# A change to a kernel

A Trainium2 kernel in raw Bass. Each change is traced through the code before it is run; then its result is given, and at the end why.

## The inputs

From the reference program:

~~~python
D_MODEL = 1024
BATCH = 1
SEQ = 1024
DEPTH = 1
DEC_BATCH = 8
DEC_SEQ = 1
PAST_LEN = 2048
PAGE_SIZE = 128
HEAD_DIM = 64
DIL_GROUPS = ((128, 1), (512, 4), (2048, 16))
N_GROUPS = 3
HEADS_PER_GROUP = 4
N_DIL_HEADS = N_GROUPS * HEADS_PER_GROUP
DIL_WIDTH = N_DIL_HEADS * HEAD_DIM
DIL_OUT = HEADS_PER_GROUP * HEAD_DIM
BLOCK = 128
POOL_WINDOWS = (2, 4, 8, 16)
POOL_GROUP = 128
POOL_WIDTH = POOL_GROUP * len(POOL_WINDOWS)
POOL_STATE = max(POOL_WINDOWS) - 1
MEM_LEN = 256
MEM_HEADS = 4
MEM_HEAD_DIM = 128
MEM_WIDTH = MEM_HEADS * MEM_HEAD_DIM
N_BUCKETS = 32
MAX_DISTANCE = 2048
D_FF = 2816
N_BRANCH = 3
IN_COLS = 3 * DIL_WIDTH + POOL_WIDTH + MEM_WIDTH + N_BRANCH * D_MODEL
EPS = 1e-6
NEG_INF = -1e30
kernel_name = "hybrid_dilated_pool_memory_decoder_step"
_drawn_inputs = setup_inputs
def setup_inputs(seed: int = 0) -> dict:
    key = jax.random.key(seed)
    ks = iter(jax.random.split(key, 40))
    f32 = jnp.float32
    def nrm(shape, scale):
        return jax.random.normal(next(ks), shape, f32) * scale
    def gain(shape):
        return 1.0 + nrm(shape, 0.1)
    D = D_MODEL
    inp = {}
    inp["x_prompt"] = nrm((BATCH, SEQ, D), 1.0)
    inp["x_sample"] = nrm((DEC_BATCH, DEC_SEQ, D), 1.0)
    for g, (win, dil) in enumerate(DIL_GROUPS):
        inp["cache_win%d_kv" % g] = nrm((DEPTH, DEC_BATCH, min(win, PAST_LEN), 2, HEADS_PER_GROUP, HEAD_DIM), 1.0)
    inp["state_pool"] = nrm((DEPTH, DEC_BATCH, POOL_STATE, POOL_WIDTH), 1.0)
    inp["cache_mem_kv"] = nrm((DEPTH, DEC_BATCH, MEM_LEN, 2, MEM_HEADS, MEM_HEAD_DIM), 1.0)
    inp["mem_prompt"] = nrm((BATCH, MEM_LEN, D), 1.0)
    inp["rel_bias"] = nrm((N_BUCKETS, N_DIL_HEADS), 0.5)
    inp["g_ffn1"] = gain((DEPTH, D))
    inp["w1_gate"] = nrm((DEPTH, D, D_FF), D ** -0.5)
    inp["w1_up"] = nrm((DEPTH, D, D_FF), D ** -0.5)
    inp["w1_down"] = nrm((DEPTH, D_FF, D), D_FF ** -0.5)
    inp["g_mix"] = gain((DEPTH, D))
    inp["w_in"] = nrm((DEPTH, D, IN_COLS), D ** -0.5)
    inp["w_pool"] = nrm((DEPTH, len(POOL_WINDOWS), POOL_GROUP, POOL_GROUP), POOL_GROUP ** -0.5)
    inp["pool_scale"] = gain((DEPTH, POOL_WIDTH))
    inp["g_mem"] = gain((DEPTH, D))
    inp["w_mem_kv"] = nrm((DEPTH, D, 2 * MEM_WIDTH), D ** -0.5)
    inp["w_oa"] = nrm((DEPTH, DIL_OUT, D), DIL_OUT ** -0.5)
    inp["w_ob"] = nrm((DEPTH, POOL_WIDTH, D), POOL_WIDTH ** -0.5)
    inp["w_oc"] = nrm((DEPTH, MEM_WIDTH, D), MEM_WIDTH ** -0.5)
    inp["w_out"] = nrm((DEPTH, D, D), D ** -0.5)
    inp["g_ffn2"] = gain((DEPTH, D))
    inp["w2_gate"] = nrm((DEPTH, D, D_FF), D ** -0.5)
    inp["w2_up"] = nrm((DEPTH, D, D_FF), D ** -0.5)
    inp["w2_down"] = nrm((DEPTH, D_FF, D), D_FF ** -0.5)
    inp["g_final"] = gain((D,))
    return inp
def setup_inputs(seed=0):
    import zlib
    import numpy as np
    out = dict(_drawn_inputs(seed))
    spreads = {}
    factors = {}
    for name, (base, spread) in spreads.items():
        noise = np.random.default_rng([zlib.crc32(name.encode()), seed]).standard_normal(out[name].shape)
        drawn = base * np.exp(spread * noise) if base else spread * noise
        out[name] = __import__('jax').numpy.asarray(drawn.astype(out[name].dtype))
    for name, factor in factors.items():
        out[name] = (out[name] * factor).astype(out[name].dtype)
    return out
~~~

## The kernel

This version passes the check below. Parts that the changes do not touch are left out, as marked.

~~~python
from contextlib import ExitStack
import math
import numpy as np
import concourse.bass as bass
from concourse import mybir
F32 = mybir.dt.float32
F32R = mybir.dt.float32r
ALU = mybir.AluOpType
ACT = mybir.ActivationFunctionType
AX_X = mybir.AxisListType.X
P = 128
D = 1024
SEQ = 1024
NS = 8
# ... lines 15 to 19 left out
TB = SEQ // P
# ... lines 21 to 25 left out
class Count:
    def __init__(self, eng, sem, base=0):
        self.eng, self.sem, self.base, self.n = eng, sem, base, 0
    def then_wait(self, ins):
        self.n += 1
        ins.then_inc(self.sem, 1)
# ... lines 32 to 37 left out
class Stage:
# ... lines 39 to 46 left out
    def sem(self, name):
        sem = self.nc.alloc_semaphore(f"{self.name}_{name}")
        SEMS.append(sem)
        return sem
# ... lines 51 to 56 left out
class Stream:
# ... lines 58 to 65 left out
    def load(self, sp, n, w, col, i=None):
        if not isinstance(n, int) or n > 0:
            sp.wait_ge(self.split, 2 * n)
        first = col if i is None else col(i)
        sp.dma_start(self.raw[:, :, :], w[:, :, bass.ds(first, 2 * P)]).then_inc(self.arrived, 16)
# ... lines 71 to 96 left out
def load_tokens(nc, m, i, gains, first):
    with Stage(nc, "load") as st:
# ... lines 99 to 129 left out
        def _(sp):
            sp.dma_start(m.ident[:, :], i["const_ident"]).then_inc(small_in, 16)
# ... lines 132 to 140 left out
            sp.dma_start(m.stream.raw[:, :, :], first).then_inc(m.raw_in, 16)
# ... lines 142 to 144 left out
        def _(pe):
# ... lines 146 to 182 left out
        def _(act):
# ... lines 184 to 204 left out
        def _(dve):
# ... lines 206 to 270 left out
    def __init__(self, st, m, which, banks, sq=None, ssum=None):
# ... lines 272 to 314 left out
FRESH = (1, 2, 5, 3)
# ... lines 316 to 329 left out
        self.space = ExitStack()
# ... lines 331 to 429 left out
    def gpsimd(self, gp, j):
        gp.wait_ge(self.combined, 3 * j + 1)
        gp.wait_ge(self.gained_act, 2 * K2 * (j + 1))
        self.difference(gp, 7, 3, 7, j, self.combined_gp)
# ... lines 434 to 460 left out
    def gpsimd(self, gp, q):
        self.arrived(gp, q)
        if q:
            gp.wait_ge(self.ready, len(ORDER) * q)
        gp.tensor_tensor(self.sum(0), self.block(1, 0), self.block(1, 1), ALU.add).then_inc(self.made, 1)
        gp.tensor_tensor(self.sum(2), self.block(0, 0), self.block(1, 0), ALU.subtract).then_inc(self.made, 1)
        gp.wait_ge(self.made, 4 * q + 1)
        gp.tensor_tensor(self.sum(1), self.sum(0), self.block(0, 0), ALU.subtract).then_inc(self.made, 1)
        gp.wait_ge(self.made, 4 * q + 3)
        gp.tensor_tensor(self.sum(3), self.block(0, 1), self.sum(1), ALU.subtract).then_inc(self.made, 1)
# ... lines 471 to 484 left out
class Down:
# ... lines 486 to 498 left out
    def wait_step(self, engine, s):
        c, f = divmod(s, FT)
# ... lines 501 to 504 left out
    def load(self, sp, s):
        c, f = divmod(s, FT)
# ... lines 507 to 530 left out
    def tensor(self, pe, s, taken):
        c, f = divmod(s, FT)
# ... lines 533 to 545 left out
    def add(self, dve, n):
        c, o = divmod(n, KD)
# ... lines 548 to 550 left out
def ffn(nc, m, name, which, w_gate, w_up, w_down, rest, next_norm, then):
    with Stage(nc, name) as st:
# ... lines 553 to 581 left out
        def _(sp):
            def store(i, j):
                sp.wait_ge(taken, TAKES * (group(2 * i + 1, j) + 1))
                for row in range(2):
                    out = hid_out[:, 2 * i + row, :].rearrange("p (n c) -> p n c", n=2)[:, :, j * QW:(j + 1) * QW]
                    sp.dma_start(out, hid[:, j, 2 * row:2 * row + 2, :]).then_inc(hid_stored[j], 16)
            for q in range(SIDES):
                if q + 1 < SIDES:
                    lefts.load(sp, q + 1)
                elif then is not None:
                    sp.wait_ge(lefts.ready, ALL * SIDES)
                    stream.load(sp, stream.base, *then)
                if q % 2:
                    store(q // 2, 0)
# ... lines 596 to 599 left out
                    store(q // 2, 1)
# ... lines 601 to 603 left out
        def _(pe):
            def one(q, j, n):
# ... lines 606 to 617 left out
                for k in range(K2):
                    first, last = k == 0 and p in FRESH, k == K2 - 1
                    pe.matmul(out, w_h[:, k, :], a_h[:, k, :], start=first, stop=False, skip_group_check=True)
# ... lines 621 to 636 left out
        def _(act):
# ... lines 638 to 676 left out
            def normed(n):
                c, o = divmod(n, KD)
# ... lines 679 to 682 left out
            for s in range(2, DOWN_STEPS):
                c, f = divmod(s, FT)
                down.scalar(act, s)
                if then is not None and s in (6, 8):
# ... lines 687 to 694 left out
        def _(dve):
# ... lines 696 to 699 left out
            def take(q, j, n):
                g = group(q, j)
                i, up = divmod(q, 2)
# ... lines 703 to 750 left out
            for s in range(2, DOWN_STEPS):
                c, f = divmod(s, FT)
                down.vector(dve, s)
                if then is not None and s in (6, 8):
# ... lines 755 to 768 left out
        def _(gp):
# ... lines 770 to 796 left out
def final(nc, m, g_final, y_prompt, y_sample):
    BLOCKS = TB + 1
    with Stage(nc, "final") as st:
# ... lines 800 to 818 left out
        def _(pe):
            for b in range(BLOCKS):
                if b >= 4:
                    pe.wait_ge(normed, b - 3)
                for k in range(KD):
                    last = pe.transpose(m.ps[rows(b), 2 * (b % 4) + k // 4, (k % 4) * P:(k % 4 + 1) * P],
                                        m.x[:, k, b * P:min((b + 1) * P, T)], m.ident[:, :])
                last.then_inc(turned, 1)
        @block.scalar
        def _(act):
# ... lines 829 to 841 left out
        def _(dve):
# ... lines 843 to 857 left out
        def _(sp):
# ... lines 859 to 867 left out
HG = 4
DH = 64
GW = HG * DH
# ... lines 871 to 873 left out
MH = 4
MEM = 256
MEM_W = MH * P
Z_COL = 3 * QKV
QM_COL = Z_COL + POOL_W
GATE_COL = QM_COL + MEM_W
NEG = -1e30
REACH = 128
RES = GW + 2 * HG
class Product:
    def __init__(self, st, m, w, cols, pairs, then, banks=2 * NCH):
        self.banks = banks
        self.m, self.w, self.cols, self.pairs, self.then = m, w, cols, pairs, then
# ... lines 887 to 889 left out
    def load(self, sp):
        self.m.stream.load_all(sp, self.pairs, self.w, self.cols, self.then)
    def tensor_pair(self, pe, i, ready=None, after=None, rest=None, before=None):
        stream = self.m.stream
        for n in range(2 * NCH):
            t, c = divmod(n, NCH)
# ... lines 896 to 922 left out
    def vector_pair(self, dve, i, take, after=None, before=None, more=True):
        for n in range(2 * NCH):
            t, c = divmod(n, NCH)
# ... lines 926 to 969 left out
    def tile(self, *shape):
        n = math.prod(shape)
        flat = self.tensor[:, self.at:self.at + n]
        self.at += n
        assert self.at <= self.size
        if len(shape) == 1:
            return flat
        if len(shape) == 2:
            return flat.rearrange("p (a b) -> p a b", a=shape[0])
        return flat.rearrange("p (a b c) -> p a b c", a=shape[0], b=shape[1])
FRONT_COLS = ([QM_COL + i * (2 * P) for i in range(MH // 2)] +
# ... lines 981 to 983 left out
PAIR_G = [MH // 2 + 3 * g for g in range(NG + 1)]
BESIDE_SIZE = 9220
# ... lines 986 to 988 left out
def front(nc, m, i, o, w_in, then, rest):
    with Stage(nc, "front") as st:
        beside = st.sbuf("beside", [P, BESIDE_SIZE])
        first, second, third = (Space(beside, BESIDE_SIZE) for _ in range(3))
        outer = Space(m.outer, OUTER_SIZE)
        q, kt, v = outer.tile(MH, T), outer.tile(MH, MEM), outer.tile(MEM // P, MEM_W)
# ... lines 995 to 997 left out
        keys = MemoryKeys(st, m, first, i["mem_prompt"], i["w_mem_kv"], o["new_mem_kv_prompt"], kt, v)
        jobs = MemoryJobs(st, m, second, keys, q, kt, v, i["cache_mem_kv"])
        tiles = AttentionTiles(third)
        groups = []
        for g in range(NG):
            groups.append(Attention(st, m, g, qkv[g], tiles, o[f"new_win{g}_kv_prompt"], jobs,
                                    groups[-1] if groups else None))
        pairs = len(FRONT_COLS)
        main = Product(st, m, w_in, None, pairs, then, banks=NCH)
        block = st.block()
        def take(dve, i, t, c, src):
# ... lines 1009 to 1013 left out
            g, part = divmod(i - PAIR_G[0], 3)
            return take_group(dve, m, g, part, t, c, qkv[g], src)
        def takes_start(dve, n):
            if n == UNITS * PAIR_G[0]:
                dve.wait_ge(keys.x_stored, 16)
            if n == UNITS * PAIR_G[1]:
                dve.wait_ge(jobs.prompt.stored, 16 * TB)
# ... lines 1021 to 1023 left out
        def _(sp):
            for n in range(1, pairs):
                m.stream.load(sp, main.base + n, w_in, FRONT_COLS[n])
            m.stream.load(sp, main.base + pairs, *then)
        @block.tensor
        def _(pe):
            def sides(u):
                if u < U_JOBS:
                    keys.tensor(pe, u)
                if u >= U_JOBS:
                    jobs.tensor(pe, u - U_JOBS)
                for g in range(NG):
                    if u >= U_GROUP[g]:
                        groups[g].tensor(pe, u - U_GROUP[g])
# ... lines 1038 to 1040 left out
        def _(act):
            rest.scalar(act)
            for n in range(pairs):
                for t in range(2):
                    for c in range(NCH):
                        u = n * UNITS + t * NCH + c
                        if u < U_JOBS:
                            keys.scalar(act, u)
                        if u >= U_JOBS:
                            jobs.scalar(act, u - U_JOBS)
                        for g in range(NG):
                            if u >= U_GROUP[g]:
                                groups[g].scalar(act, u - U_GROUP[g])
                    main.scalar_next(act, n, t)
        @block.vector
        def _(dve):
            def sides(u):
                if u < U_JOBS:
                    keys.vector(dve, u)
                if u >= U_JOBS:
                    jobs.vector(dve, u - U_JOBS)
                for g in range(NG):
                    if u >= U_GROUP[g]:
                        groups[g].vector(dve, u - U_GROUP[g])
                takes_start(dve, u)
            main.vector_start(dve)
            rest.vector(dve)
            rest.vector_inverts(dve, range(NCH))
            for n in range(pairs):
                main.vector_pair(dve, n, take, before=lambda u: sides(n * UNITS + u))
        @block.gpsimd
        def _(gp):
            keys.gpsimd(gp)
            groups[0].load_bias(gp)
            jobs.gpsimd(gp)
            for g in range(NG):
                groups[g].gpsimd(gp, groups[g + 1] if g + 1 < NG else None)
            for g in range(NG):
                groups[g].stores_over(gp)
        main.close()
def take_group(dve, m, g, part, t, c, qkv, src):
    dil = GROUPS[g][1]
    n_l = (min(CHUNKS[c][0] + CHUNKS[c][1], SEQ) - CHUNKS[c][0]) // dil
    l0 = CHUNKS[c][0] // dil
    if c == NCH - 1:
        dve.tensor_tensor(m.s_qkv[:, part * (2 * NG) + (2 * g + t), :], src[:, SEQ - CHUNKS[c][0]:], m.rstd[:, SEQ:T],
# ... lines 1087 to 1101 left out
class Attention:
    RING = 3
    RESULTS = 4
    def __init__(self, st, m, g, qkv, tiles, new_kv, jobs, prev):
        self.m, self.g, self.qkv, self.jobs, self.prev = m, g, qkv, jobs, prev
# ... lines 1107 to 1109 left out
        self.pace = 2 if any(own for _, own in self.blocks) else 1
# ... lines 1111 to 1119 left out
        self.scored = st.sem(f"g{g}_scored")
# ... lines 1121 to 1127 left out
        self.weighed = st.sem(f"g{g}_weighed")
# ... lines 1129 to 1136 left out
    def store(self, gp, dram, b, first, tile, stored):
        rows = P // self.parts
        for part in range(self.parts):
            r, l0 = divmod(b * P + part * rows, self.length)
            dst = dram.rearrange("(l r) c -> r l c", r=self.dil)[r, l0 - first:l0 - first + rows, :]
            gp.dma_start(dst, tile[part * rows:(part + 1) * rows, :]).then_inc(stored, 16)
    def load_bias(self, gp):
        if self.prev:
            gp.wait_ge(self.prev.bias_ready, 1)
        for i, h in enumerate(self.head_at):
            row = self.m.bias_rows[self.g, self.g * HG + h, :]
            gp.dma_start(self.bias_raw[:, i, :], bass.AP(row.tensor, row.offset, [[1, P], [1, 2 * P]])
                         ).then_inc(self.bias_in, 16)
    def gpsimd(self, gp, then):
        for b in range(TB):
            if b == 3 and then:
                then.load_bias(gp)
            if self.keeps[b]:
                gp.wait_ge(self.kv_taken, b + 1)
                self.store(gp, self.kv_out, b, self.kept, self.kv[:, b % self.RING, :], self.kv_stored[b % self.RING])
            if b >= 1:
                self.store_result(gp, b - 1)
        self.store_result(gp, TB - 1)
    def store_result(self, gp, b):
        gp.wait_ge(self.res_taken, b + 1)
        self.store(gp, self.m.group_out[:, self.g, :], b, 0, self.res[:, b % self.RESULTS, :],
                   self.res_stored[b % self.RESULTS])
    def turn_keys(self, pe, b):
# ... lines 1165 to 1170 left out
        for i in range(4):
            last = pe.transpose(self.m.ps[:, self.kv_bank, i * P:(i + 1) * P], self.qkv[:, 2 + i, b * P:(b + 1) * P],
                                self.m.ident[:, :])
        last.then_inc(self.kv_turned, 1)
    def prompt_over(self, pe):
# ... lines 1176 to 1180 left out
        else:
            self.jobs.over(pe)
    def scores(self, pe, b):
# ... lines 1184 to 1191 left out
        last.then_inc(self.scored, 1)
    def turn(self, pe, b):
# ... lines 1194 to 1197 left out
        for kb in range(0 if self.blocks[b][1] else 1, 2):
            for i in range(HG):
                last = pe.transpose(self.m.ps[:, 5 + kb, i * P:(i + 1) * P], self.prob[:, i, kb * P:(kb + 1) * P],
                                    self.m.ident[:, :])
        last.then_inc(self.p_turned, 1)
    def weigh(self, pe, b):
        pe.wait_ge(self.p_taken_act, b + 1)
        pe.wait_ge(self.p_taken_dve, b + 1)
        pe.wait_ge(self.kv_taken, min(b + self.pace, TB))
        if b >= 1:
            pe.wait_ge(self.res_taken, b)
        first = 0 if self.blocks[b][1] else 1
        for i, h in enumerate(self.head_at):
            for kb in range(first, 2):
                last = pe.matmul(self.m.ps[:, 7, h * DH:(h + 1) * DH], self.turned[:, kb, i, :],
                                 self.kv[:, (b - 1 + kb) % self.RING, GW + h * DH:GW + (h + 1) * DH],
                                 start=kb == first, stop=kb == 1)
        last.then_inc(self.weighed, 1)
    def tensor(self, pe, u):
        weighed, turned, scored = self.at(u)
        if weighed is not None:
            self.weigh(pe, weighed)
        if turned is not None:
            self.turn(pe, turned)
        if scored is not None:
            self.turn_keys(pe, scored)
            self.scores(pe, scored)
    def at(self, u):
        if self.pace == 2:
            j, odd = divmod(u, 2)
# ... lines 1228 to 1231 left out
    def scalar(self, act, u):
        _, turned, scored = self.at(u)
        if turned is not None:
            act.wait_ge(self.p_turned, turned + 1)
            if turned >= 1:
                act.wait_ge(self.weighed, turned)
            act.activation(self.turned[:, 1, :, :], self.m.ps[:, 6, :].rearrange("p (i q) -> p i q", i=HG),
                           ACT.Copy).then_inc(self.p_taken_act, 1)
        if scored is not None:
            self.copy_keys(act, scored)
            act.wait_ge(self.negated, scored + 1)
            if scored >= 1:
                act.wait_ge(self.p_turned, scored)
            w = self.seen(scored)
            for i in range(HG):
                act.activation(self.prob[:, i, w], self.logit[:, i, w], ACT.Exp, bias=self.neg[:, i:i + 1],
                               accum_out=self.res[:, scored % self.RESULTS, GW + i:GW + i + 1]).then_inc(self.exped, 1)
# ... lines 1249 to 1259 left out
    def copy_keys(self, act, b):
# ... lines 1261 to 1263 left out
        before = b - self.RING
        if before >= 0:
            act.wait_ge(self.weighed, before + self.pace)
# ... lines 1267 to 1270 left out
    def vector(self, dve, u):
        weighed, turned, scored = self.at(u)
        if u == 0:
            self.set_bias(dve)
        if weighed is not None:
            dve.wait_ge(self.weighed, weighed + 1)
            dve.tensor_copy(self.res[:, weighed % self.RESULTS, 0:GW], self.m.ps[:, 7, 0:GW]).then_inc(self.res_taken, 1)
        if turned is not None:
            dve.wait_ge(self.p_turned, turned + 1)
            if turned >= 1:
                dve.wait_ge(self.weighed, turned)
# ... lines 1282 to 1286 left out
        if scored is not None:
            self.soft(dve, scored)
# ... lines 1289 to 1295 left out
    def soft(self, dve, b):
        w = self.seen(b)
        dve.wait_ge(self.scored, b + 1)
# ... lines 1299 to 1312 left out
class MemoryKeys:
    MT = MEM // P
    U_NORM, U_TURN, PRODUCTS, U_KT = 2, 4, (6, 7, 10, 11), 9
    def __init__(self, st, m, space, mem_prompt, w_mem_kv, new_mem_kv, kt, v):
# ... lines 1317 to 1320 left out
        self.tok = space.tile(self.MT, D)
        self.k = space.tile(self.MT, MEM_W)
        self.turned_m = space.tile(KD, MEM)
        self.stat = space.tile(2, self.MT)
# ... lines 1325 to 1341 left out
    def gpsimd(self, gp):
        gp.wait_ge(self.m.bias_stored, 16)
        gp.dma_start(self.tok[:, :, :], self.mem_prompt.rearrange("a (t p) d -> p (a t) d", p=P)).then_inc(self.tok_in, 16)
        gp.dma_start(self.w[:, :, :], self.w_v[:, :, 0:D // 2]).then_inc(self.w_arrived, 16)
        gp.wait_ge(self.done, self.MT)
        gp.dma_start(self.w[:, :, :], self.w_v[:, :, D // 2:D]).then_inc(self.w_arrived, 16)
        gp.dma_start(self.m.x_kept, self.m.x[:, :, :]).then_inc(self.x_stored, 16)
        gp.wait_ge(self.taken, self.MT)
        gp.dma_start(self.out[:, :, 0:MEM_W], self.k[:, :, :]).then_inc(self.stored, 16)
        gp.wait_ge(self.taken, 2 * self.MT)
        gp.dma_start(self.out[:, :, MEM_W:], self.v[:, :, :]).then_inc(self.stored, 16)
        gp.wait_ge(self.stored, 32)
        gp.wait_ge(self.x_stored, 16)
    def scalar(self, act, u):
        if u == self.U_NORM:
            act.wait_ge(self.tok_in, 16)
            for t in range(self.MT):
# ... lines 1359 to 1362 left out
        if u == self.U_TURN:
            act.wait_ge(self.squared, self.MT)
# ... lines 1365 to 1372 left out
    def vector(self, dve, u):
        if u == self.U_NORM:
            dve.wait_ge(self.squared, self.MT)
            dve.tensor_scalar(self.stat[:, 1, :], self.stat[:, 0, :], 1.0 / D, EPS, ALU.mult, ALU.add).then_inc(self.shifted, 1)
        if u == self.U_NORM + 1:
# ... lines 1378 to 1380 left out
            for t in range(self.MT):
                dve.tensor_scalar(self.tok[:, t, :], self.tok[:, t, :], self.stat[:, 0, t:t + 1], None,
                                  ALU.mult).then_inc(self.normed, 1)
        if u - 1 in self.PRODUCTS:
            n = self.PRODUCTS.index(u - 1)
            half, t = divmod(n, self.MT)
            dve.wait_ge(self.done, n + 1)
            dve.tensor_copy((self.v if half else self.k)[:, t, :], self.m.ps[:, self.product_bank(n), :]).then_inc(self.taken, 1)
    def tensor(self, pe, u):
        m = self.m
        if u == self.U_TURN:
            pe.wait_ge(self.normed, self.MT)
            for k in range(KD):
                for t in range(self.MT):
                    last = pe.transpose(m.ps[:, 3 + k // 2, (k % 2) * MEM + t * P:(k % 2) * MEM + (t + 1) * P],
                                        self.tok[:, t, k * P:(k + 1) * P], m.ident[:, :])
                if k % 2:
                    last.then_inc(self.turned, 1)
        if u in self.PRODUCTS:
            n = self.PRODUCTS.index(u)
            half, t = divmod(n, self.MT)
# ... lines 1402 to 1407 left out
        if u == self.U_KT:
            pe.wait_ge(self.taken, self.MT)
            for h in range(MH):
                for t in range(self.MT):
                    last = pe.transpose(m.ps[:, 6 + h // 2, (h % 2) * MEM + t * P:(h % 2) * MEM + (t + 1) * P],
                                        self.k[:, t, h * P:(h + 1) * P], m.ident[:, :])
            last.then_inc(self.kt_done, 1)
    def over(self, pe):
        pe.wait_ge(self.taken, 2 * self.MT)
        pe.wait_ge(self.kt_taken, 1)
class MemoryAttention:
    MT = MEM // P
    HALVES = 2 * TB
    def __init__(self, st, m, space, keys, q, kt, v):
        self.m, self.keys, self.q, self.kt, self.v, self.scale = m, keys, q, kt, v, P ** -0.5
        self.prob = space.tile(2, MEM)
        self.turned = space.tile(self.MT, 2, P)
        self.scored = st.sem("m_scored")
# ... lines 1426 to 1432 left out
        self.weighed = st.sem("m_weighed")
# ... lines 1434 to 1439 left out
    def tensor(self, pe, u):
        if 0 <= u - 2 < self.HALVES:
            self.weigh(pe, u - 2)
        if 0 <= u - 1 < self.HALVES:
            self.turn(pe, u - 1)
        if u < self.HALVES:
            self.scores(pe, u)
    def scores(self, pe, n):
        if n == 0:
            self.keys.over(pe)
# ... lines 1450 to 1454 left out
        last.then_inc(self.scored, 1)
    def turn(self, pe, n):
# ... lines 1457 to 1459 left out
        for t in range(self.MT):
            for e in range(2):
                last = pe.transpose(self.m.ps[:, 5, (2 * t + e) * P:(2 * t + e + 1) * P],
                                    self.prob[:, e, t * P:(t + 1) * P], self.m.ident[:, :])
        last.then_inc(self.p_turned, 1)
    def weigh(self, pe, n):
        pe.wait_ge(self.p_taken, n + 1)
        if n >= 1:
            pe.wait_ge(self.res_taken, n)
        for e, h in enumerate(self.heads(n)):
            for t in range(self.MT):
                last = pe.matmul(self.m.ps[:, 6, e * P:(e + 1) * P], self.v[:, t, h * P:(h + 1) * P],
                                 self.turned[:, t, e, :], start=t == 0, stop=t == self.MT - 1)
        last.then_inc(self.weighed, 1)
    def scalar(self, act, u):
        if 0 <= u - 2 < self.HALVES:
            n = u - 2
            act.wait_ge(self.weighed, n + 1)
            act.activation(self.q[:, 2 * (n % 2):2 * (n % 2) + 2, self.queries(n)],
                           self.m.ps[:, 6, 0:2 * P].rearrange("p (e q) -> p e q", e=2), ACT.Copy).then_inc(self.res_taken, 1)
        if 0 <= u - 1 < self.HALVES:
            n = u - 1
            act.wait_ge(self.p_turned, n + 1)
            if n >= 1:
                act.wait_ge(self.weighed, n)
            act.activation(self.turned[:, :, :, :], self.m.ps[:, 5, :].rearrange("p (t e q) -> p t e q", t=self.MT, e=2),
# ... lines 1486 to 1494 left out
    def top(self, dve, n):
        dve.wait_ge(self.scored, n + 1)
# ... lines 1497 to 1505 left out
        dve.reciprocal(self.stat[:, n % 2, 3, :], self.stat[:, n % 2, 2, :]).then_inc(self.inverted, 1)
        dve.wait_ge(self.inverted, n + 1)
        dve.tensor_tensor(self.prob[:, :, :], self.prob[:, :, :],
                          self.stat[:, n % 2, 3, :].unsqueeze(2).to_broadcast([P, 2, MEM]), ALU.mult).then_inc(self.normal, 1)
    def store(self, gp, b):
        gp.wait_ge(self.res_taken, 2 * (b + 1))
        gp.dma_start(self.m.mem_out[:, :, b * P:(b + 1) * P], self.q[:, :, b * P:(b + 1) * P]).then_inc(self.stored, 16)
# ... lines 1513 to 1519 stand in the diff
        self.tok = st.sbuf("tok", [NS, MEM_W])
        self.score = st.sbuf("score", [P, self.MT, NS, MH])
        self.prob = st.sbuf("prob", [self.ROWS, self.MT, P])
        self.flat = self.prob[:, :, :].rearrange("p t r -> p (t r)")
        self.small = st.sbuf("small", [self.ROWS, 4])
        self.p_cols = st.sbuf("p_cols", [P, self.MT, self.ROWS])
        self.key_in = [st.sem(f"s_key_in{i}") for i in range(2)]
        self.val_in = [st.sem(f"s_val_in{i}") for i in range(2)]
# ... lines 1528 to 1530 left out
        self.tok_out = st.sem("s_tok_out")
        self.multiplied = st.sem("s_multiplied")
        self.scored = st.sem("s_key_scored")
        self.rowed = st.sem("s_rowed")
        self.own = st.sem("s_side_own")
        self.maxed = st.sem("s_maxed")
        self.exped = st.sem("s_exped")
        self.normal = st.sem("s_normal")
# ... lines 1539 to 1553 stand in the diff
        gp.wait_ge(self.tok_out, 16)
    def load_near(self, gp, n):
        if n >= 2:
            gp.wait_ge(self.multiplied, n - 1)
        gp.dma_start(self.near[:, n % 2, :], self.m.s_query[n, :].partition_broadcast(P)).then_inc(self.near_in[n % 2], 16)
    def tensor(self, pe, u):
        m = self.m
        if u == self.U_TOK:
            for h in range(MH):
                last = pe.transpose(m.ps[0:NS, 7, h * P:(h + 1) * P], self.q[:, h, SEQ:T], m.ident[:, :])
            last.then_inc(self.tok_done, 1)
        if u == self.U_ROWS:
            pe.wait_ge(self.tok_taken, 1)
            pe.wait_ge(self.scored, NS)
            for t in range(self.MT):
                last = pe.transpose(m.ps[0:self.ROWS, 7, t * P:(t + 1) * P],
                                    self.score[:, t, :, :].rearrange("p n h -> p (n h)"), m.ident[:, :])
            last.then_inc(self.rowed, 1)
        if u == self.U_COLS:
            pe.wait_ge(self.normal, 1)
            for t in range(self.MT):
# ... lines 1575 to 1593 stand in the diff
            dve.wait_ge(self.tok_done, 1)
            dve.tensor_copy(self.tok[:, :], m.ps[0:NS, 7, :]).then_inc(self.tok_taken, 1)
        n = u - self.U_KEYS
        if 0 <= n < NS:
            dve.wait_ge(self.near_in[n % 2], 16 * (n // 2 + 1))
            dve.wait_ge(self.key_in[n % 2], 16 * (n // 2 + 1))
            keys = self.keys[n % 2]
            dve.tensor_tensor(keys, keys, self.near[:, n % 2, :].unsqueeze(1).to_broadcast([P, self.MT, MEM_W]),
                              ALU.mult).then_inc(self.multiplied, 1)
            dve.wait_ge(self.multiplied, n + 1)
            dve.tensor_reduce(self.score[:, :, n, :], keys.rearrange("p t (h d) -> p t h d", h=MH), AX_X,
                              ALU.add).then_inc(self.scored, 1)
        if u == self.U_ROWS:
            order = Count(dve, self.own)
            dve.wait_ge(self.rowed, 1)
            order.then_wait(dve.tensor_copy(self.flat, m.ps[0:self.ROWS, 7, 0:MEM]))
            order.then_wait(dve.tensor_reduce(self.small[:, 0:1], self.flat, AX_X, ALU.max))
            dve.tensor_scalar(self.small[:, 1:2], self.small[:, 0:1], -self.scale, None, ALU.mult).then_inc(self.maxed, 1)
        if u == self.U_ROWS + 1:
            dve.wait_ge(self.exped, 1)
            dve.reciprocal(self.small[:, 3:4], self.small[:, 2:3]).then_inc(self.own, 1)
            dve.wait_ge(self.own, 3)
            dve.tensor_scalar(self.flat, self.flat, self.small[:, 3:4], None, ALU.mult).then_inc(self.normal, 1)
        if u == self.U_COLS:
# ... lines 1618 to 1627 stand in the diff
            act.activation(self.flat, self.flat, ACT.Exp, bias=self.small[:, 1:2], scale=self.scale,
                           accum_out=self.small[:, 2:3]).then_inc(self.exped, 1)
# ... lines 1630 to 1638 stand in the diff
        self.prompt.tensor(pe, u)
        self.sample.tensor(pe, u)
    def scalar(self, act, u):
        self.prompt.scalar(act, u)
        self.sample.scalar(act, u)
    def vector(self, dve, u):
        if u < self.prompt.HALVES:
            self.prompt.top(dve, u)
        self.sample.vector(dve, u)
        if u < self.prompt.HALVES:
            self.prompt.normalise(dve, u)
    def over(self, pe):
# ... lines 1651 to 1679 stand in the diff
LATE_STEP = SEQ // SLOTS
U_POOL, U_SAMPLE = 2, 42
class Late:
    def __init__(self, st, m, sources):
        self.m, self.sources = m, sources
        kt = max(kt for _, kt in BRANCHES)
        self.high = st.sbuf("late_h", [P, kt, T], F32R)
# ... lines 1687 to 1690 left out
        self.before = [sum((SLOTS + 1) * kt for _, kt in BRANCHES[:j]) for j in range(len(BRANCHES))]
        self.loads = [sum(kt for _, kt in BRANCHES[:j + 1]) for j in range(len(BRANCHES))]
# ... lines 1693 to 1731 left out
def blend(nc, m, i, o, w_in, w_o, w_out, next_norm, then):
    with Stage(nc, "blend") as st:
        most = max(kt for _, kt in BRANCHES)
# ... lines 1735 to 1744 left out
        late = Late(st, m, ((m.mem_out, m.s_mem, None, None),
# ... lines 1746 to 1763 left out
        proj = Product(st, m, w_out, lambda i: i * (2 * P), out_pairs, then)
# ... lines 1765 to 1771 left out
        def sides(s, n):
            u = s * units + n
            jobs = []
            if U_POOL <= u < U_SAMPLE:
                jobs.append((pool, u - U_POOL))
            if u >= U_SAMPLE:
                jobs.append((samples, u - U_SAMPLE))
            return jobs
# ... lines 1780 to 1782 left out
        def _(sp):
            def load_o(p):
                j, n = divmod(p, BRANCH_STEPS // 2)
# ... lines 1786 to 1791 left out
            for p in range(1, pairs):
                j, n = divmod(p, BRANCH_STEPS // 2)
# ... lines 1794 to 1800 left out
            sp.dma_start(stream.raw[:, :, :], then).then_inc(m.raw_in, 16)
        @block.tensor
        def _(pe):
# ... lines 1804 to 1841 left out
        def _(act):
# ... lines 1843 to 1853 left out
            def step(s):
                j, first, last = branch(s), s % BRANCH_STEPS == 0, s == steps - 1
                for c in range(NCH):
                    if first and c < 2:
# ... lines 1858 to 1876 left out
            for s in range(steps):
                step(s)
            mix_parts(2, (KD - 1,))
            def pair(i, last):
                for n in range(units):
                    t, c = divmod(n, NCH)
# ... lines 1883 to 1892 left out
        def _(dve):
# ... lines 1894 to 1917 left out
            def step(s):
                j, first, last = branch(s), s % BRANCH_STEPS == 0, s == steps - 1
                for c in range(NCH):
                    if first and c < 2:
# ... lines 1922 to 1943 left out
            for s in range(steps):
                step(s)
# ... lines 1946 to 1956 left out
        def _(gp):
# ... lines 1958 to 1970 left out
PAD = 16
# ... lines 1972 to 1974 left out
class PoolCombine:
# ... lines 1976 to 1980 left out
    def __init__(self, st, m, space, state_pool, w_pool, new_pool_prompt, new_pool_sample):
# ... lines 1982 to 1988 left out
        self.whole = self.part[:, :, 0, 0:GW]
# ... lines 1990 to 1993 left out
        self.first = space.tile(PAD)
# ... lines 1995 to 2018 left out
        self.order = None
# ... lines 2020 to 2023 left out
    def gpsimd(self, gp):
        gp.dma_start(self.hist[0:NS * HIST, :], self.state_pool.rearrange("a n r c -> (a n r) c")).then_inc(self.pool_in, 16)
        gp.dma_start(self.w[:, :, :], self.w_pool.rearrange("a g c d -> c (a g) d")).then_inc(self.pool_in, 16)
        gp.dma_start(self.inv[:, :, :], self.m.inv_in).then_inc(self.pool_in, 16)
        gp.wait_ge(self.taken, 2)
        gp.dma_start(self.new_prompt.rearrange("a n r c -> (a n r) c"), self.hist[0:HIST, :]).then_inc(self.new_stored, 16)
        gp.dma_start(self.new_sample.rearrange("a n r c -> (a n r) c"), self.zstok[:, :]).then_inc(self.new_stored, 16)
        for k in range(NPOOL):
            gp.wait_ge(self.copied, NCH * (k + 1))
            gp.dma_start(self.m.pool_out[:, k, :], self.z[:, k, PAD:PAD + SEQ]).then_inc(self.pool_stored, 16)
        gp.wait_ge(self.new_stored, 32)
        gp.wait_ge(self.pool_stored, 16 * NPOOL)
        gp.wait_ge(self.s_copied, 1)
        gp.dma_start(self.part, self.m.group_out.rearrange("(b p) g c -> p b g c", p=P)).then_inc(self.part_in, 16)
        gp.wait_ge(self.att_copied, 4)
        gp.dma_start(self.m.att_out, self.attended).then_inc(self.att_stored, 16)
        gp.wait_ge(self.att_stored, 16)
    def tensor(self, pe, u):
        m = self.m
        if u == 0:
            for k in range(NPOOL):
                pe.transpose(m.ps[0:HIST, 3, k * P:(k + 1) * P], self.z[:, k, PAD + SEQ - HIST:PAD + SEQ], m.ident[:, :])
                pe.transpose(m.ps[0:NS, 4, k * P:(k + 1) * P], self.z[:, k, PAD + SEQ:PAD + T], m.ident[:, :])
            pe.wait_ge(self.pool_in, 48)
            for k in range(NPOOL):
                last = pe.transpose(m.ps[:, 5, k * NS * HIST:(k + 1) * NS * HIST], self.hist[0:NS * HIST, k * P:(k + 1) * P],
                                    m.ident[0:NS * HIST, 0:NS * HIST])
# ... lines 2051 to 2060 left out
        if u == self.U_TURN:
            pe.wait_ge(self.summed, 1)
            for n in range(4):
                k, half = divmod(n, 2)
                for b in range(4):
                    last = pe.transpose(m.ps[:, 3 + n, b * P:(b + 1) * P], self.whole[:, 4 * half + b, k * P:(k + 1) * P],
                                        m.ident[:, :])
                last.then_inc(self.att_turned, 1)
    def scalar(self, act, u):
# ... lines 2070 to 2083 left out
        if u == self.U_TURN + 1:
            act.wait_ge(self.att_turned, 4)
            for n in range(4):
                k, half = divmod(n, 2)
                act.activation(self.attended[:, k, half * 512:(half + 1) * 512], m.ps[:, 3 + n, :],
                               ACT.Copy).then_inc(self.att_copied, 1)
    def finish_group(self, dve, k, src):
        z, order, window = self.z, self.order, POOL_WINDOWS[k]
# ... lines 2092 to 2094 left out
        order.then_wait(dve.tensor_tensor(self.first[:, :], src[:, PAD:2 * PAD], self.inv[:, k, :], ALU.mult))
        order.then_wait(dve.tensor_tensor(zk[:, 0:PAD], self.first[:, :], zk[:, 0:PAD], ALU.subtract))
# ... lines 2097 to 2100 left out
    def vector(self, dve, u):
# ... lines 2102 to 2128 left out
        if 0 <= n < 2 * NG:
            g, par = divmod(n, 2)
            vals = self.part[:, :, g, 0:GW].rearrange("p b (hh par d) -> p par b hh d", hh=2, par=2)[:, par]
            weight = self.fall[:, g, :, 2 * par:2 * par + 2].unsqueeze(3).to_broadcast([P, TB, 2, DH])
            self.order.then_wait(dve.tensor_tensor(vals, vals, weight, ALU.mult))
# ... lines 2134 to 2138 left out
        order, top = self.order, self.top
# ... lines 2140 to 2146 left out
        order, part, fall, den = self.order, self.part, self.fall, self.den
# ... lines 2148 to 2156 left out
class SampleAttention:
    ROWS = NS * HG
    U_TOK, U_KEYS, U_LOGITS, U_ROWS, U_COLS, U_VALUES = 0, 4, 16, 18, 21, 22
    U_OUT = U_VALUES + 4 * NG + 1
    def __init__(self, st, nc, m, space, caches, new_kv, pool):
        self.nc, self.m, self.new_kv, self.pool = nc, m, new_kv, pool
        rows = self.ROWS
        self.sources = [caches[g].rearrange("a n (r d) c h e -> r d (a n) c (h e)", d=GROUPS[g][1])[:, 0] for g in range(NG)]
        self.cache = [space.tile(NS, GW) for _ in range(2)]
        self.tok = space.tile(3 * QKV)[0:NS, :]
        self.near = space.tile(2, 2 * GW)
# ... lines 2168 to 2171 left out
        self.p_cols = space.tile(NG, rows)
# ... lines 2173 to 2186 left out
        self.scored = st.sem("a_scored")
# ... lines 2188 to 2196 left out
        self.weighed = st.sem("a_weighed")
        self.att_taken = st.sem("a_att_taken")
        self.order = None
    def load(self, gp, p):
        side, g = divmod(p, NG)
# ... lines 2202 to 2204 left out
    def gpsimd(self, gp):
        m = self.m
        self.load(gp, 0)
        self.load(gp, 1)
        gp.dma_start(self.own_of[:, :], m.own_in).then_inc(self.own_of_in, 16)
        gp.wait_ge(self.tok_taken, 5)
        gp.dma_start(m.s_tok, self.tok[:, 0:QKV]).then_inc(self.tok_out, 16)
        for g in range(NG):
            dst = self.new_kv[g].rearrange("a n t c h e -> (a n t) c (h e)")
            for side in range(2):
                gp.dma_start(dst[:, side, :], self.tok[:, (1 + side) * QKV + g * GW:(1 + side) * QKV + (g + 1) * GW]
                             ).then_inc(self.stored, 16)
        gp.wait_ge(self.tok_out, 16)
        for s in range(4 * NG):
            if s >= 2:
                gp.wait_ge(self.scored, s - 1)
            g, q = divmod(s, 4)
            row = m.s_tok[2 * q:2 * q + 2, g * GW:(g + 1) * GW]
            gp.dma_start(self.near[:, s % 2, :].rearrange("p (n c) -> p n c", n=2), row.partition_broadcast(P)
                         ).then_inc(self.near_in[s % 2], 16)
            if q == 1 and g >= 1:
                self.load(gp, g + 1)
        gp.wait_ge(self.multiplied, 12)
        self.load(gp, 4)
        gp.wait_ge(self.new_scored, 1)
        with self.nc.allow_non_contiguous_dma(reason="96 scores"):
            for g in range(NG):
                gp.dma_start(m.new_scores[:, :, g], self.new_score[:, g, :]).then_inc(self.new_out, 16)
            gp.wait_ge(self.new_out, 16 * NG)
            gp.dma_start(self.prob[:, :, REACH], m.new_scores.rearrange("n h g -> (n h) g")).then_inc(self.new_back, 16)
        gp.wait_ge(self.weighed, 1)
        self.load(gp, 5)
        gp.wait_ge(self.stored, 16 * 2 * NG)
        gp.wait_ge(self.att_taken, 4)
    def tensor(self, pe, u):
        m, rows = self.m, self.ROWS
        if u == self.U_TOK:
            pe.wait_ge(self.pool.att_copied, 4)
            for i in range(2 * NG * 3):
                last = pe.transpose(m.ps[0:NS, 3 + i // 4, (i % 4) * P:(i % 4 + 1) * P], m.s_qkv[:, i, :], m.ident[:, :])
            last.then_inc(self.tok_turned, 1)
        if u == self.U_ROWS:
            pe.wait_ge(self.tok_taken, 5)
            pe.wait_ge(self.logits, 1)
            for g in range(NG):
                last = pe.transpose(m.ps[0:rows, 7, g * P:(g + 1) * P], self.score[:, g, :, :].rearrange("p n h -> p (n h)"),
                                    m.ident[:, :])
            last.then_inc(self.rowed, 1)
        if u == self.U_COLS:
            pe.wait_ge(self.normal, 2)
            pe.wait_ge(self.own_of_in, 16)
            for g in range(NG):
                pe.transpose(m.ps[:, 3, g * rows:(g + 1) * rows], self.prob[:, g, 0:REACH], m.ident[0:rows, 0:rows])
# ... lines 2258 to 2260 left out
        if 0 <= s < 4 * NG:
            self.weigh(pe, *divmod(s, 4))
    def weigh(self, pe, g, q):
        m, rows, p = self.m, self.ROWS, NG + g
        if g == 0 and q == 0:
            pe.wait_ge(self.cols_taken, 2)
            for c in range(2):
                for g_new in range(NG):
                    v = 2 * QKV + g_new * GW + c * P
                    pe.matmul(m.ps[:, 5 + c, 0:rows], self.tok[:, v:v + P], self.new_p[:, g_new, :], start=g_new == 0,
                              stop=False, skip_group_check=True)
        if q == 0:
            self.loaded(pe, p)
        for c in range(2):
            for n in range(2 * q, 2 * q + 2):
                last = pe.matmul(m.ps[:, 5 + c, n * HG:(n + 1) * HG], self.cache[p % 2][:, n, c * P:(c + 1) * P],
                                 self.p_cols[:, g, n * HG:(n + 1) * HG], start=False,
                                 stop=g == NG - 1 and n == NS - 1, skip_group_check=True)
        if q == 3:
            last.then_inc(self.weighed, 1)
# ... lines 2281 to 2285 left out
    def vector(self, dve, u):
# ... lines 2287 to 2295 left out
        if 0 <= s < 4 * NG:
# ... lines 2297 to 2303 left out
            dve.tensor_reduce(self.score[:, g, 2 * q:2 * q + 2, :].rearrange("p n h -> p (n h)"),
                              prod.rearrange("p (s d) -> p s d", d=DH), AX_X, ALU.add).then_inc(self.scored, 1)
# ... lines 2306 to 2314 left out
        if u == self.U_ROWS + 2:
# ... lines 2316 to 2319 left out
            for g in range(NG):
                ins = dve.tensor_scalar(self.diag[:, g, :], m.ident[0:rows, 0:rows], self.prob[:, g, REACH:REACH + 1],
                                        None, ALU.mult)
            ins.then_inc(self.normal, 1)
# ... lines 2324 to 2329 left out
        if u == self.U_OUT:
            dve.wait_ge(self.weighed, NG)
# ... lines 2332 to 2336 left out
    def set_logits(self, dve):
        m, order = self.m, self.order
        dve.wait_ge(self.scored, 4 * NG)
        for g in range(NG):
            ins = dve.scalar_tensor_tensor(self.score[:, g, :, :], self.score[:, g, :, :], DH ** -0.5,
                                           m.cache_bias[:, g, :].unsqueeze(1).to_broadcast([P, NS, HG]), ALU.mult, ALU.add)
        ins.then_inc(self.logits, 1)
# ... lines 2344 to 2363 left out
        m.ident = sb("ident", [P, P])
# ... lines 2365 to 2372 left out
        m.s_mem = sb("s_mem", [P, MH, NS])
        m.stream = Stream(nc, ctx)
        m.raw_in, m.raw_base = nc.alloc_semaphore("raw_in"), 0
        m.ps = ctx.enter_context(nc.psum_tensor("ps", [P, 8, 512], F32))
# ... lines 2377 to 2412 left out
    for g, (_, dil) in enumerate(GROUPS):
# ... lines 2414 to 2440 left out
~~~

## The check

Each version is built for the chip and then run in the instruction-level simulator with its race detector on. The run must end, and the outputs must be finite and agree with the reference within bounds. A version can fail by a data race, a semaphore race, a deadlock, NaN or inf, wrong values, a read of memory that it has not written, or a refusal by the build. The simulator fills memory that was never written with NaN and refuses most reads of bytes that still belong to an earlier tile. The race detector takes semaphore waits and drains, with what follows from them, as order. Queue order serves between TensorE's matmuls and transposes, except in the row-tile case below; on another engine it does not order a compute instruction's write after an earlier compute instruction's read, whatever the distance. It also counts as data races, when nothing orders them, two engines on one PSUM bank and 32-partition quadrant, reads included; two matmuls from different row tiles of one tiling mode into one bank and quadrant; and two Pool instructions in which different Q7 cores both read or both write the same 16 partitions, the cores being counted from each operand's start partition. A wait on an engine's compute instruction covers its earlier compute instructions. Most reads of SBUF or PSUM bytes last written under another tensor's name are refused, padding included.

## Change 1, to the kernel above

~~~diff
--- before.py
+++ after.py
@@ -1513,7 +1513,10 @@
 class SampleMemory:
     MT = MEM // P
     ROWS = NS * MH
-    U_TOK, U_KEYS, U_ROWS, U_COLS, U_WEIGH, U_OUT = 0, 3, 11, 13, 14, 18
+    U_TOK, U_KEYS, U_ROWS, U_COLS, U_WEIGH = 0, 3, 11, 13, 14
+    ROUNDS, STRIP = 2, 32
+    EACH = NS // ROUNDS
+    OWN_VALUES = 5
     def __init__(self, st, m, q, cache):
         self.m, self.q, self.scale = m, q, P ** -0.5
         self.c_v = cache.rearrange("a n (t p) c h e -> p (a n) t c (h e)", p=P)
@@ -1539,15 +1542,17 @@
         self.coled = st.sem("s_coled")
         self.cols_taken = st.sem("s_cols_taken")
         self.weighed = st.sem("s_weighed")
+        self.wide_taken = st.sem("s_wide_taken")
+        self.wide_turned = st.sem("s_wide_turned")
         self.mem_taken = st.sem("s_mem_taken")
     def load_keys(self, gp, n):
         if n >= 2:
             gp.wait_ge(self.scored, n - 1)
         gp.dma_start(self.keys[n % 2], self.c_v[:, n, :, 0, :]).then_inc(self.key_in[n % 2], 16)
     def load_values(self, gp, n):
-        if n >= 2:
-            gp.wait_ge(self.weighed, n - 1)
-        gp.dma_start(self.vals[n % 2], self.c_v[:, n, :, 1, :]).then_inc(self.val_in[n % 2], 16)
+        if n >= self.OWN_VALUES:
+            gp.wait_ge(self.scored, NS)
+        gp.dma_start(self.vals[n], self.c_v[:, n, :, 1, :]).then_inc(self.val_in[n // self.EACH], 16)
     def store_token(self, gp):
         gp.wait_ge(self.tok_taken, 1)
         gp.dma_start(self.m.s_query, self.tok[:, :]).then_inc(self.tok_out, 16)
@@ -1575,19 +1580,35 @@
                 last = pe.transpose(m.ps[:, 7, t * self.ROWS:(t + 1) * self.ROWS], self.prob[:, t, :],
                                     m.ident[0:self.ROWS, 0:self.ROWS])
             last.then_inc(self.coled, 1)
-        if self.U_WEIGH <= u < self.U_WEIGH + NS // 2:
-            for n in range(2 * (u - self.U_WEIGH), 2 * (u - self.U_WEIGH) + 2):
-                self.weigh(pe, n)
-    def weigh(self, pe, n):
-        if n == 0:
+        r, turn = divmod(u - self.U_WEIGH, 2)
+        if 0 <= r < self.ROUNDS:
+            (self.turn_wide if turn else self.weigh)(pe, r)
+    def weigh(self, pe, r):
+        if r == 0:
             pe.wait_ge(self.cols_taken, 1)
-        pe.wait_ge(self.val_in[n % 2], 16 * (n // 2 + 1))
+        else:
+            pe.wait_ge(self.mem_taken, r)
+        pe.wait_ge(self.val_in[r], 16 * self.EACH)
+        for t in range(self.MT):
+            for e in range(self.EACH):
+                last = pe.matmul(self.m.ps[e * self.STRIP:(e + 1) * self.STRIP, 7, :], self.p_cols[:, t, :],
+                                 self.vals[r * self.EACH + e][:, t, :], start=t == 0, stop=t == self.MT - 1)
+        last.then_inc(self.weighed, 1)
+    def wide(self, r):
+        return self.vals[r * self.EACH][:, 0, :]
+    def turn_wide(self, pe, r):
+        pe.wait_ge(self.wide_taken, r + 1)
         for h in range(MH):
-            col = n * MH + h
-            for t in range(self.MT):
-                last = pe.matmul(self.m.ps[:, 7, col:col + 1], self.vals[n % 2][:, t, h * P:(h + 1) * P],
-                                 self.p_cols[:, t, col:col + 1], start=t == 0, stop=t == self.MT - 1)
-        last.then_inc(self.weighed, 1)
+            last = pe.transpose(self.m.ps[:, 7, h * P:(h + 1) * P], self.wide(r)[:, h * P:(h + 1) * P], self.m.ident[:, :])
+        last.then_inc(self.wide_turned, 1)
+    def pick(self, dve, r):
+        dve.wait_ge(self.wide_turned, r + 1)
+        for h in range(MH):
+            first = h * P + r * self.EACH * MH + h
+            step = self.STRIP + MH
+            ins = dve.tensor_copy(self.m.s_mem[:, h, r * self.EACH:(r + 1) * self.EACH],
+                                  self.m.ps[:, 7, first:first + (self.EACH - 1) * step + 1:step])
+        ins.then_inc(self.mem_taken, 1)
     def vector(self, dve, u):
         m = self.m
         if u == self.U_TOK:
@@ -1618,10 +1639,12 @@
             dve.wait_ge(self.coled, 1)
             dve.tensor_copy(self.p_cols[:, :, :], m.ps[:, 7, 0:self.MT * self.ROWS].rearrange("p (t r) -> p t r", t=self.MT)
                             ).then_inc(self.cols_taken, 1)
-        if u == self.U_OUT:
-            dve.wait_ge(self.weighed, NS)
-            dve.tensor_copy(m.s_mem[:, :, :], m.ps[:, 7, 0:self.ROWS].rearrange("p (n h) -> p h n", h=MH)
-                            ).then_inc(self.mem_taken, 1)
+        r, turn = divmod(u - self.U_WEIGH, 2)
+        if 0 <= r < self.ROUNDS and not turn:
+            dve.wait_ge(self.weighed, r + 1)
+            dve.tensor_copy(self.wide(r), m.ps[:, 7, :]).then_inc(self.wide_taken, 1)
+        if 0 <= r < self.ROUNDS and turn:
+            self.pick(dve, r)
     def scalar(self, act, u):
         if u == self.U_ROWS:
             act.wait_ge(self.maxed, 1)
@@ -1630,9 +1653,10 @@
 class MemoryJobs:
     def __init__(self, st, m, space, keys, q, kt, v, cache):
         self.sample = SampleMemory(st, m, q, cache)
-        self.sample.vals = [space.tile(SampleMemory.MT, MEM_W) for _ in range(2)]
+        self.sample.vals = [space.tile(SampleMemory.MT, MEM_W) for _ in range(SampleMemory.OWN_VALUES)]
         self.sample.keys = [space.tile(SampleMemory.MT, MEM_W) for _ in range(2)]
         self.sample.near = space.tile(2, MEM_W)
+        self.sample.vals += self.sample.keys + [self.sample.near]
         self.prompt = MemoryAttention(st, m, space, keys, q, kt, v)
         self.prompt.stat = st.sbuf("m_stat", [P, 2, 4, 2])
     def tensor(self, pe, u):
@@ -1651,29 +1675,26 @@
         pe.wait_ge(self.prompt.exped, 2 * self.prompt.HALVES)
         pe.wait_ge(self.prompt.p_taken, self.prompt.HALVES)
         pe.wait_ge(self.prompt.res_taken, self.prompt.HALVES)
-        pe.wait_ge(self.sample.mem_taken, 1)
+        pe.wait_ge(self.sample.mem_taken, SampleMemory.ROUNDS)
     def gpsimd(self, gp):
         for n in range(2):
             self.sample.load_keys(gp, n)
-        for n in range(2):
-            self.sample.load_values(gp, n)
         self.sample.store_token(gp)
         for n in range(2):
             self.sample.load_near(gp, n)
         for n in range(2, NS):
             self.sample.load_near(gp, n)
             self.sample.load_keys(gp, n)
-        for b in range(5):
+            if n - 2 < SampleMemory.OWN_VALUES:
+                self.sample.load_values(gp, n - 2)
+        for b in range(4):
             self.prompt.store(gp, b)
-        for n in range(2, 4):
+        for n in range(SampleMemory.OWN_VALUES, NS):
             self.sample.load_values(gp, n)
-        self.prompt.store(gp, 5)
-        for n in range(4, NS):
-            self.sample.load_values(gp, n)
-        for b in range(6, TB):
+        for b in range(4, TB):
             self.prompt.store(gp, b)
         gp.wait_ge(self.prompt.stored, 16 * TB)
-        gp.wait_ge(self.sample.weighed, NS)
+        gp.wait_ge(self.sample.weighed, SampleMemory.ROUNDS)
 BRANCHES = ((2, MH), (1, NPOOL), (0, 2))
 BRANCH_STEPS = KD
 SLOTS = 4
~~~

### Trace

**Step 1. The diff in order.**
- Constants: `U_OUT` goes; `ROUNDS, STRIP = 2, 32`, `EACH = 4` and `OWN_VALUES = 5` arrive.
- Semaphores: `wide_taken` and `wide_turned` are added.
- `load_values`: one buffer per sequence, `val_in[n // 4]`, with a wait on `scored` from n = 5.
- `tensor`, `weigh`, `turn_wide`, `pick`: probabilities become stationary, values moving; bank 7, four strips of 32 partitions, then transposes and strided picks into `s_mem`.
- `vector`: copy of bank 7 into `wide(r)`, then `pick`.
- `MemoryJobs`: five own value tiles in `second`; the two key tiles and `near` serve as values 5 to 7.
- `over`, `gpsimd`: new counts, new DMA order.

**Step 2. Does the space hold?** Each value tile is 2·512 = 1024 elements. Values take 0 to 5120, keys 5120 to 7168, near 7168 to 8192. `prob = space.tile(2, MEM)` ends at 8704 and `turned = space.tile(self.MT, 2, P)` at 9216. `BESIDE_SIZE` is 9220, so the assertion holds with 4 elements (16 bytes in fp32) to spare; the buffer itself does not grow.

**Step 3. Does the larger `second` collide with `first`?** Both lie over `beside`. `keys.gpsimd` ends at `gp.wait_ge(self.stored, 32)`, whose second store waited for `taken` 4. `taken` 4 follows `done` 4, and PE's last product at u = 11 comes after its key transposes at u = 9, so the PE reads of `tok`, `k`, `turned_m` and `w` are finished, and the DMA read of `k` is covered by `stored`. Every job DMA is issued later on gp. The moved `prob` and `turned` are first written after `scores(0)`, which calls `self.keys.over(pe)`: `taken` 4 and `kt_taken`. The store of `k` is not ordered by that, but `k` must miss 8192 to 9216. The tiles printed are tok 2048, k 1024, turned_m 2048, stat 4; `w` (8·512 = 4096) completes 9220 exactly. With `w` first, k is at 6144 to 7168; with `w` last, at 2048 to 3072. It misses in both.

**Step 4. Does it collide with `third`?** `groups[0].load_bias(gp)` runs before `jobs.gpsimd`. If `bias_raw` lay in `third` between 6144 (the old end of `second`) and 9216, its bytes would now be overwritten. The allocation of `bias_raw` is left out, so this stays unresolved. Other attention writes follow `over`, which waits for `mem_taken` 2. DVE's `set_bias` follows its own wait on `wide_turned` 2, which covers PE's earlier prompt `weigh(15)` at the same u = 17.

**Step 5. DMA loads, by hand.** In the loop n = 2..6 loads values 0..4; n = 7 loads none. Values 5, 6, 7 come after `store(3)`, each waiting `scored >= 8`. `scored` 8 follows the eighth `tensor_reduce`, the last reader of keys, and that follows the eighth multiplication, the last reader of `near`. Earlier DMA writes there were waited for through `key_in` and `near_in` (64 in each slot). So reuse is ordered. The tile shapes agree: near is `tile(2, MEM_W)`, like a value tile.

Counts: `val_in[0]` gets n = 0..3, `val_in[1]` gets n = 4..7, each 4·16 = 64. PE waits `16 * self.EACH` = 64, the full total, so partial completions of several DMAs cannot meet it early. The Trainium skill's DMA page warns of shared semaphores at intermediate values; this wait is not one.

**Step 6. The matmuls.** Stationary `p_cols[:, t, :]` is [128, 32], moving `[128, 512]`, output 32 partitions by 512 fp32, one bank. e = 0..3 starts at partitions 0, 32, 64, 96. Could the interleaved `start=t == 0` clear a neighbour's partial sum? The Trainium skill's PSUM page puts the zero region at the bank times the written quadrants, so each strip is its own group and t = 1 accumulates rightly. All use the full contraction of 128, so no two row tiles meet. How a group check takes the four open strips is not printed.

**Step 7. The indices.** Row of `p_cols` is n·4 + h. For n = 4r + e the wanted value is at partition 32e + 16r + 4e + h, column 128h + d. After the transpose it is at partition d, column 128h + 16r + h + 36e. The code has `first = h * P + r * self.EACH * MH + h`, `step = 36`. First: r = 0, h = 0 reads 0, 36, 72, 108. Middle: r = 0, h = 2 reads 258, 294, 330, 366. Last: r = 1, h = 3 reads 403, 439, 475, 511, where the slice stops at 512. Each is four elements into `s_mem[:, h, 4r:4r+4]`, filling all eight. The unused rows of `wide` are other sequences' probabilities times these values: written and finite, so the identity transposes bring no NaN.

**Step 8. Bank 7 and `wide` ordering.** PE waits `cols_taken` 1, writes and increments `weighed`; DVE waits r + 1, copies and increments `wide_taken`; PE waits and transposes; DVE waits `wide_turned`, picks and increments on the last of four copies. Round 1 waits `mem_taken` 1. PE and DVE alternate strictly. `wide(0)` is value 0, `wide(1)` is value 4, an own tile; each is overwritten only after `weighed` r + 1, when its matmul readers have ended. Value 4 is not read in round 0.

**Step 9. Can it hang?** PE u = 14 weighs, DVE u = 14 copies; PE u = 15 transposes, DVE u = 15 picks; u = 16, 17 repeat. DVE at 14 waits for PE's unit 14, whose `turn(13)` needs DVE's `normalise` of unit 13. PE at 15 needs DVE's units 14 only. On gp, `store(3)` needs `res_taken` 8 from u = 9 and the loads need `scored` 8 from u = 10, both before PE's u = 16. Negative r for u < 14 is excluded by `0 <= r`. Final waits of 2 on `weighed` and `mem_taken` match two increments; no printed line still uses `U_OUT` of this class.

**Step 10. Operands.** The DVE copies have one PSUM input at 4-byte fp32 and SBUF outputs; the stride of 36 stays in the free dimension. The output partitions 0/32/64/96 are legal column tiles.

**Step 11. Forecast.** No fault is found on printed lines. What remains is the unseen place of `bias_raw` and the group check's view of four open groups. The riskiest new access is the load of values 5 to 7 over keys and near, closed by `gp.wait_ge(self.scored, NS)`. The forecast is a pass.

Verdict before the run: it passes the check (chance of passing: 77 in 100).

### Result

The version failed with a data race.

~~~text
RaceCondition: Single-core race (core 0)
WRITE(front_beside) without proper synchronization with prior op WRITE(front_beside) that updates front_g0_bias_in to 16, but this WRITE only waited on front_g0_bias_in >= 0. Both are SDMA packets (numbered per (queue, engine) ring, over the whole run, in the order their producers registered them): prior is packets on SWDGE queue 0 (qPoolDynamic) engines 0,1,2,3,4,5,6,7,8,9,10,11,12,13,14,15 (#6 on engine 0); current is packets on SWDGE queue 0 (qPoolDynamic) engines 0,1,2,3,4,5,6,7,8,9,10,11,12,13,14,15 (#11 on engine 0): same ring (engine 0), but no packet from #6 up to (not including) #11 c [cut]
Prior Instruction I-14511 :  PL DMACopy wait:S[front_k_x_stored]>=16 out=[dt.float32@front_beside_set+6692:[[9220, 128], [1, 256]]] in=[dt.float32@bias_rows_set:[[1, 128], [1, 256]]] queue=qPoolDynamic mode=Copy oob_is_err=True cce_op=AluOpType.bypass single_packet=False ant_dge_precooked=False  update:S[front_g0_bias_in]+=16
Current Instruction I-14516 :  PL DMACopy out=[dt.float32@front_beside_set+6144:[[9220, 128], [512, 2], [1, 512]]] in=[dt.float32@in_cache_mem_kv_set+262144:[[1024, 128], [131072, 2], [1, 512]]] queue=qPoolDynamic mode=Copy oob_is_err=True cce_op=AluOpType.bypass single_packet=False ant_dge_precooked=False  update:S[front_s_key_in1]+=16
~~~

## Trying a fix

Step 4 found it: `bias_raw` starts at element 6692 of `front_beside`, inside the key load at 6144 (`s_key_in1`). `groups[0].load_bias(gp)` must follow the last use of `keys[1]` and `near`; the waits ending `jobs.gpsimd` already supply that order.

~~~diff
--- before.py
+++ after.py
@@ -1072,6 +1072,6 @@
         def _(gp):
             keys.gpsimd(gp)
+            jobs.gpsimd(gp)
             groups[0].load_bias(gp)
-            jobs.gpsimd(gp)
             for g in range(NG):
                 groups[g].gpsimd(gp, groups[g + 1] if g + 1 < NG else None)
~~~

`jobs.gpsimd` ends after `weighed` 2, which covers the value reads, and `scored` 8 covers the key and near reads, so the bias loads come last on those bytes. The new risk is a deadlock: `set_bias` now likely waits for all prompt stores. Group 0's products come first, so its first unit likely follows the last job unit. A second race, in bank 7 or in unprinted tiles of `third`, could still have been hidden. A pass is likely. Chance of passing: 85 in 100.

The patched version passed the check.

The run confirms that the early bias load was the fault and that the new order neither deadlocks nor hides a second race; the patched version was not run on a chip. It cures the fault and keeps the whole change. It gives up the bias load's overlap with the memory jobs. The wait on `prompt.stored` is more than these bytes need; a load right after the `weighed` wait, placed first, would do. The forecast guessed at `set_bias` and the units: the body of `set_bias` and the values of `U_JOBS` and `U_GROUP` are left out. Group 0's products come first only among the groups; `FRONT_COLS` begins at `QM_COL`, and `PAIR_G` puts two pairs of memory queries before them.

## Why change 1 failed

The Trainium skill's DMA page gives the deciding rule: a later DMA's write is not ordered after an earlier DMA's write, even on one queue; a completion semaphore that is waited for orders them. Before the change the two calls stood in the same order with no wait between them. Disjoint addresses protected them, because `second` ended below the bias rows.

A chip would be harmed (not run): if the bias lands first, keys overwrite it before `set_bias`; if it lands late, it can corrupt a key tile. A bare wait on `bias_in` would still lose the bias.

The trace in hindsight. Step 4 named the place: "If `bias_raw` lay in `third` between 6144 (the old end of `second`) and 9216, its bytes would now be overwritten." It then left this unresolved, and step 11 forecast a pass with the question open.

The printed code points the other way. `load_bias` waits for `self.prev.bias_ready`, so the groups likely share one raw bias buffer, and `AttentionTiles(third)` is the storage that they share. The index `self.bias_raw[:, i, :]` with four heads of `2 * P` makes 1024 elements.

In the passing kernel the bias was loaded before the jobs ran and likely read after them, so within `beside` it had to lie above 6144. The new `second` reaches 9216 of 9220, which leaves 4 elements. Any place in `beside` then collides. The exact start comes only from the message.

Step 2's sum was correct, but an assertion on one `Space` says nothing about another over the same buffer. The counts of step 5 hold on recount, but its sentence "Earlier DMA writes there were waited for through `key_in` and `near_in`" overlooks one: the bias load was also an earlier DMA write there, `bias_in` counts it, and the key load at 6144 did not wait for it. Step 11 for the same reason names the wrong access as the riskiest: `gp.wait_ge(self.scored, NS)` orders values 5 to 7 after the key and `near` reads, and does nothing between the bias load and the key load at 6144, both issued before it. Step 3 misses a line: `keys.gpsimd` ends at `gp.wait_ge(self.x_stored, 16)`, not at `gp.wait_ge(self.stored, 32)`; its argument stands, and the patched version leaves it untouched.

To carry over. When a tile set grows inside a buffer that several allocators overlay, check every early load into the other overlays against the new end; being issued earlier on the same queue does not order a DMA's write before the next one's, and a wait for its completion semaphore in between does. Data still to be read from those bytes also needs the later load to stay off them until that read is done.
